# A change to a kernel

A Trainium2 kernel in Tile for eight cores. Each change is traced through the code before it is run; then its result is given, and at the end why.

## The inputs

From the reference program:

~~~python
D_MODEL = 1024
BATCH = 1
SEQ = 1024
DEPTH = 2
RMS_EPS = 1e-5
CONV_WIDTH = 4
MLSTM_HEADS = 4
MLSTM_DH = D_MODEL // (2 * MLSTM_HEADS)
MLSTM_W = MLSTM_HEADS * MLSTM_DH
MLSTM_CHUNK = 64
DIFF_HEADS = 4
DIFF_DH = D_MODEL // (4 * DIFF_HEADS)
DIFF_DV = 2 * DIFF_DH
DIFF_QK_W = DIFF_HEADS * DIFF_DH
DIFF_W = DIFF_HEADS * DIFF_DV
Q_BLOCK = 128
AB_SPLITS = (2 * MLSTM_W, MLSTM_W, MLSTM_W, MLSTM_HEADS, MLSTM_HEADS,
             2 * DIFF_QK_W, 2 * DIFF_QK_W, DIFF_W)
AB_IN = sum(AB_SPLITS)
AB_OUT_IN = MLSTM_W + DIFF_W
SSM_INNER = 2 * D_MODEL
SSM_HEADDIM = 64
SSM_HEADS = SSM_INNER // SSM_HEADDIM
SSM_STATE = 128
SSM_GROUPS = 8
SSM_HPG = SSM_HEADS // SSM_GROUPS
SSM_CONV_CH = SSM_INNER + 2 * SSM_GROUPS * SSM_STATE
SSM_IN = SSM_INNER + SSM_CONV_CH + SSM_HEADS
SSM_CHUNK = 64
D_FF = 4 * D_MODEL
kernel_name = "hybrid_mlstm_diffattn_mamba2"
~~~

The reference program's inputs, by name, type and shape, before any split over the cores:

~~~text
x: bfloat16 [1, 1024, 1024]
norm_mix_g: bfloat16 [2, 1024]
norm_mlp_g: bfloat16 [2, 1024]
ab_w_in: bfloat16 [1, 1024, 3592]
ab_conv_w: bfloat16 [1, 4, 1024]
ab_conv_b: bfloat16 [1, 1024]
ab_i_bias: bfloat16 [1, 4]
ab_f_bias: bfloat16 [1, 4]
ab_mnorm_g: bfloat16 [1, 512]
ab_lam_q1: bfloat16 [1, 64]
ab_lam_k1: bfloat16 [1, 64]
ab_lam_q2: bfloat16 [1, 64]
ab_lam_k2: bfloat16 [1, 64]
ab_dnorm_g: bfloat16 [1, 512]
ab_w_out: bfloat16 [1, 1024, 1024]
ssm_w_in: bfloat16 [1, 1024, 6176]
ssm_conv_w: bfloat16 [1, 4, 4096]
ssm_conv_b: bfloat16 [1, 4096]
ssm_dt_bias: bfloat16 [1, 32]
ssm_a_log: bfloat16 [1, 32]
ssm_d: bfloat16 [1, 32]
ssm_norm_g: bfloat16 [1, 2048]
ssm_w_out: bfloat16 [1, 2048, 1024]
mlp_w1: bfloat16 [2, 1024, 4096]
mlp_w2: bfloat16 [2, 4096, 1024]
final_g: bfloat16 [1024]
~~~

## The kernel

This version passes the check below. Parts that the changes do not touch are left out, as marked.

~~~python
import math
import ml_dtypes
import numpy as np
from concourse import bass, mybir
P = 128
BF = mybir.dt.bfloat16
F32 = mybir.dt.float32
A = mybir.ActivationFunctionType
O = mybir.AluOpType
AX = mybir.AxisListType
D = 1024
HT = 512
EPS = 1e-5
# ... lines 14 to 17 left out
LN_SET = "natural_log_exp_and_others"
# ... lines 19 to 36 left out
R_MQ, R_MK, R_MBQ, R_MBK, R_MG, R_DG = 0, 4, 8, 9, 10, 11
# ... lines 38 to 40 left out
class Net:
# ... lines 42 to 54 left out
    def after(self, inst, prev, sync=False):
# ... lines 56 to 62 left out
    def log1p_exp(self, out, x):
        nc = self.nc
        nc.scalar.preload_act_table_set(LN_SET)
        nc.scalar.activation(out, x, A.Exp)
        nc.scalar.activation(out, out, A.Ln, bias=self.one)
    def load_inputs(self):
# ... lines 69 to 76 left out
        nc.scalar.preload_act_table_set(LN_SET)
# ... lines 78 to 99 left out
        src = ins["ab_w_in"][0].rearrange("(k p) c -> p k c", p=P)
        base = pid * P + (pid // 4) * 1544
        nc.sync.dma_start(out=wab[:, :, 512:520], in_=src[:, :, 2048:2056])
        nc.sync.dma_start(out=wab[:, :, 384:512], in_=src[:, :, bass.ds(h4 * P + 1536, P)])
        for j in (2, 0, 1):
            nc.sync.dma_start(out=wab[:, :, P * j:P * j + P], in_=src[:, :, bass.ds(base + 512 * j, P)])
# ... lines 106 to 114 left out
        s.dma_start(out=early[R_MG:R_MG + 1, :], in_=ins["ab_mnorm_g"][0:1, hs])
# ... lines 116 to 132 left out
    def late_loads(self):
# ... lines 134 to 136 left out
        def row(r, src, n=1):
            self.after(s.dma_start(out=late[r - L0:r - L0 + n, :], in_=src), g)
# ... lines 139 to 166 left out
    def load_w1(self, l):
        self.w1[l] = self.cst.tile([P, 8, 512], BF, name="w1", tag="w1")
        src = self.ins["mlp_w1"][l].rearrange("(k p) c -> p k c", p=P)
        for j in range(4):
            self.chain(self.nc.sync.dma_start(out=self.w1[l][:, 2 * j:2 * j + 2, :], in_=src[:, 2 * j:2 * j + 2, :]))
    def load_spill(self):
        nc, w2, src = self.nc, self.w2[1], self.ins["mlp_w2"][1]
# ... lines 174 to 179 left out
        for k, t in enumerate(spots, 16):
            rows = src[P * k:P * k + P, :]
# ... lines 182 to 189 left out
    def load_ring(self, src, n, first=0):
        out = []
        for k in range(first, first + n):
            t = self.wpool.tile([P, D], BF, name="wr", tag="wr")
            self.chain(self.nc.sync.dma_start(out=t[:], in_=src[P * k:P * k + P, :]))
            out.append(t)
        return out
    def prep(self):
        nc, cst, wk = self.nc, self.cst, self.wk
        self.epsc = cst.tile([P, 4], F32, name="epsc")
        nc.vector.memset(self.epsc[:, 0:1], EPS)
# ... lines 201 to 209 left out
        for _ in range(3):
# ... lines 211 to 216 left out
        st = cst.tile([P, 5, 2], F32, name="st0")
        jk = wk.tile([P, D], BF, name="jkx", tag="dT", bufs=2)
        pts = {}
        def stat(i):
            nc.scalar.activation(jk[:], xs[i][:], A.Square, accum_out=st[:, i, 0:1])
            nc.scalar.activation(st[:, i, 1:2], st[:, i, 0:1], A.Ln, scale=1.0 / D, bias=self.eps)
            nc.scalar.activation(st[:, i, 1:2], st[:, i, 1:2], A.Exp, scale=-0.5)
        def scale(i):
# ... lines 225 to 229 left out
        def evac(i):
            p3 = pts[i][:].rearrange("p (k t) -> p k t", k=8)
            if i < 4:
# ... lines 233 to 236 left out
                for k in range(n, 8):
                    nc.scalar.activation(h0a[:, k, P * i:P * i + P], p3[:, k, :], A.Copy, scale=gcol[:, k:k + 1])
# ... lines 239 to 242 left out
        scale(0)
# ... lines 244 to 248 left out
        scale(1)
# ... lines 250 to 252 left out
        scale(2)
# ... lines 254 to 256 left out
        scale(4)
# ... lines 258 to 260 left out
        scale(3)
# ... lines 262 to 284 left out
    def own_rows(self):
        nc = self.nc
        px = self.pj(BF, D)
        for k in range(8):
            nc.tensor.transpose(px[:, P * k:P * k + P], self.xo[:, P * k:P * k + P], self.ident)
        p3 = px[:].rearrange("p (k t) -> p k t", k=8)
        for h in range(2):
            nc.scalar.copy(self.xres[h][:], p3[:, :, 64 * h:64 * h + 64])
# ... lines 293 to 298 left out
    def col(self, r):
        return self.ecols[:, r:r + 1] if r < L0 else self.lcols[:, r - L0:r - L0 + 1]
    def scale_w1(self, l, ks, eng):
        for k in ks:
            eng.tensor_scalar(
                self.w1[l][:, k, :], self.w1[l][:, k, :],
                self.col((R_GM0, R_GM1)[l] + k), None, op0=O.mult)
# ... lines 306 to 308 left out
    def send_ag(self, src, dst):
        s = self.next_sem()
        inc = self.cc.remote_dma_broadcast_einops(dst[:], src[:], remote_sem=s, repeat="R p k t -> S p k R t")
        self.cc.wait_inc(s, inc, acquire=[dst[:]])
        return dst
    def send_a2a(self, src, dst):
        s = self.next_sem()
        inc = self.cc.remote_dma_broadcast_einops(dst, src, remote_sem=s, rearrange="R p S f -> S p R f")
# ... lines 317 to 333 left out
        nc.vector.memset(self.raw[1][:, 0:3], 0.0)
        nc.vector.memset(self.vext[:, :, 128:129], 1.0)
        nc.vector.memset(self.pre[:, 0:1], 0.0)
    def mlstm_setup2(self):
        nc, pool = self.nc, self.mx
        h4 = self.pid % 4
        self.gb = pool.tile([P, 2], F32, name="gb")
        nc.vector.tensor_copy(self.gb[:, 0:1], self.small[:, bass.ds(h4, 1)])
        nc.vector.tensor_copy(self.gb[:, 1:2], self.small[:, bass.ds(h4 + 4, 1)])
        self.mdiag = pool.tile([P, 10, P], BF, name="mdiag")
        for j in range(10):
            nc.vector.tensor_scalar(self.mdiag[:, j, :], self.ident, self.col(R_MQ + j), None, op0=O.mult)
    def m_values(self, hf, st, b):
        nc, wk = self.nc, self.wk
        ev = self.h0[hf]
        nb = 4 * hf
        if b == 0:
            st["og", hf] = wk.tile([P, 4, P], F32, name="og", tag="th", bufs=2)
        pv = self.pn() if hf == 0 and b == 3 else self.pj()
        for k in range(8):
            self.mm(pv[:, 0:258], ev[:, k, 2 * b:2 * b + 2, :].rearrange("p r t -> p (r t)"),
                    self.wab[:, k, 256:514], k == 0, k == 7)
        nc.vector.tensor_copy(st["G"][:, :, nb + b:nb + b + 1], pv[:, 256:258].unsqueeze(2))
        nc.vector.tensor_copy(self.vext[:, nb + b, 0:128], pv[:, 0:128])
        nc.scalar.copy(st["og", hf][:, b, :], pv[:, 128:256])
    def s8(self, st, name):
        st[name] = self.wk.tile([P, 8], F32, name=name, tag=f"{name}8")
        return st[name]
    def m_gate1(self, st):
        nc = self.nc
        G = st["G"]
        f1 = self.s8(st, "f1")
        nc.vector.tensor_scalar(f1[:], G[:, 1, :], self.gb[:, 1:2], None, op0=O.add)
        na = self.s8(st, "na")
        nc.vector.scalar_tensor_tensor(na[:], f1[:], -1.0, f1[:], op0=O.mult, op1=O.min)
        nc.scalar.activation(na[:], na[:], A.Exp)
        nc.scalar.activation(na[:], na[:], A.Ln, bias=self.one)
        lf = self.s8(st, "lf")
        nc.vector.scalar_tensor_tensor(lf[:], f1[:], 0.0, na[:], op0=O.min, op1=O.subtract)
        nc.vector.tensor_tensor_scan(self.pre[:, 1:9], lf[:], self.zero.broadcast_to([P, 8]),
                                     self.pre[:, 0:1], op0=O.add, op1=O.add)
    def m_gate2(self, st):
        nc, wk = self.nc, self.wk
        pF = self.ps()
        self.mm(pF[:, 0:8], self.f_upper[:], st["lf"][:], True, False)
        self.mm(pF[:, 0:8], self.f_ones[:], self.pre[:, 0:8], False, True)
        F = self.s8(st, "F")
        nc.vector.tensor_copy(F[:], pF[:, 0:8])
        nc.vector.scalar_tensor_tensor(self.u[:], st["G"][:, 0, :], self.gb[:, 0:1], F[:], op0=O.add, op1=O.subtract)
        for hf in range(2):
            st["du", hf] = du = wk.tile([P, 4, P], F32, name="du", tag="du", bufs=2)
            for b in range(4):
                c = 4 * hf + b
                nc.vector.tensor_scalar(du[:, b, :], self.f_ident[:], self.u[:, c:c + 1], None, op0=O.mult)
        nc.vector.tensor_scalar(self.ub[:], self.u[:], LN_SCALE, None, op0=O.add)
    def m_gate3(self, hf, st):
        nc = self.nc
        pU = self.ps()
        self.mm(pU[:], self.f_ones[:], st["du", hf][:].rearrange("p b t -> p (b t)"), True, True)
        init = 0.0 if hf == 0 else self.Mb[0][:, 511:512]
        nc.vector.tensor_tensor_scan(self.Mb[hf][:], pU[:], self.zero.broadcast_to([P, HT]), init,
                                     op0=O.max, op1=O.max)
    def m_diag(self, hf, st):
        nc, wk = self.nc, self.wk
        u = self.u[:, 4 * hf:4 * hf + 4]
        dd = wk.tile([P, 4, P], F32, name="dd", tag="du", bufs=2)
        Mb3 = self.Mb[hf][:].rearrange("p (b t) -> p b t", b=4)
        nc.vector.tensor_tensor(dd[:], Mb3, u.unsqueeze(2).broadcast_to([P, 4, P]), op=O.subtract)
        nc.vector.tensor_scalar(dd[:], dd[:], 0.0, None, op0=O.max)
        st["ed", hf] = ed = wk.tile([P, 4, P], BF, name="ed", tag=f"ed{hf}")
        nc.scalar.activation(ed[:], dd[:], A.Exp, scale=-1.0, bias=self.lnsc)
    def m_mask(self, hf, st):
        ed = st["ed", hf]
        self.nc.gpsimd.tensor_tensor(ed[:], ed[:], self.upper.unsqueeze(1).broadcast_to([P, 4, P]), op=O.mult)
    def m_last(self, hf, st):
        nc = self.nc
        if "md" not in st:
            self.s8(st, "md")
        md = st["md"]
        for b in range(4):
# ... lines 414 to 425 stand in the diff
        st["go", hf] = go = self.wk.tile([P, 4, P], BF, name="go", tag=f"go{hf}")
        nc.scalar.activation(og[:], og[:], A.Tanh, scale=0.5)
        nc.gpsimd.tensor_scalar(go[:], og[:], 0.5, 0.5, op0=O.mult, op1=O.add)
    def m_proj(self, hf, qi):
        t0 = HT * hf
        ps = self.project(self.h0[hf], self.wab, P * qi)
        self.nc.scalar.copy(self.raw[qi][:, 3 + t0:3 + t0 + HT], ps[:])
    def m_conv(self, hf, qi):
        nc = self.nc
        t0 = HT * hf
        pc = self.pj()
        for j in range(4):
            self.mm(pc[:], self.mdiag[:, 4 * qi + j, :], self.raw[qi][:, t0 + j:t0 + j + HT], j == 0, False)
        self.mm(pc[:], self.mdiag[:, 8 + qi, :], self.one_row[:], False, True)
        th = self.wk.tile([P, HT], F32, name="th", tag="th", bufs=2)
        nc.scalar.activation(th[:], pc[:], A.Tanh, scale=0.5)
        nc.vector.scalar_tensor_tensor(self.qk[qi][:, t0:t0 + HT], th[:], 1.0, pc[:], op0=O.add, op1=O.mult)
    def m_exp(self, hf, st, js):
        nc, wk = self.nc, self.wk
        for j in js:
            e0 = max(j - 4 * hf + 1, 0) * P
            if e0 == HT:
                continue
            E = self.evB[1 - hf][:, j].rearrange("p r t -> p (r t)")
            nc.scalar.activation(E[:, e0:HT], self.Mb[hf][:, e0:HT], A.Exp, scale=-1.0, bias=self.ub[:, j:j + 1])
            st["E", hf, j] = E
    def m_score(self, hf, st, j):
        nc, wk = self.nc, self.wk
        t0 = HT * hf
        jb = j - 4 * hf
        c0 = max(jb, 0) * P
        e0 = max(jb + 1, 0) * P
        pS = self.ps()
        self.mm(pS[:, c0:HT], self.qk[1][:, P * j:P * j + P], self.qk[0][:, t0 + c0:t0 + HT], True, True)
        if j % 2 == 0:
            st["ptp"] = wk.tile([P, 2, HT], BF, name="ptp", tag=f"pb{j // 2 % 2}", bufs=2)
        pt = st["ptp"][:, j % 2, :]
        if e0 < HT:
            nc.vector.tensor_tensor(pt[:, e0:HT], pS[:, e0:HT], st["E", hf, j][:, e0:HT], op=O.mult)
        if jb >= 0:
            nc.vector.tensor_tensor(pt[:, c0:e0], pS[:, c0:e0], st["ed", hf][:, jb, :], op=O.mult)
        st.setdefault(("PT", hf), []).append(pt)
    def m_pv(self, hf, st):
        nc, wk = self.nc, self.wk
        nb = 4 * hf
        st["pN", hf] = pN = [self.pn(), self.pn()]
        ss = wk.tile([P, 4], F32, name="ss", tag=f"ss{hf}")
        junk = wk.tile([P, P], BF, name="jk", tag="jk")
        st["m", hf] = m = wk.tile([P, 4], F32, name="m", tag=f"m{hf}")
        for i in range(2):
            for b in (2 * i, 2 * i + 1):
                dst = pN[i][:, 129 * (b % 2):129 * (b % 2) + 129]
                for j in range(nb + b + 1):
                    self.mm(dst, st["PT", hf][j][:, P * b:P * b + P], self.vext[:, j, :], j == 0, j == nb + b)
            den = pN[i][:, 0:258].rearrange("p (b c) -> p b c", c=129)[:, :, 128]
            for c in (2 * i, 2 * i + 1):
                nc.scalar.activation(junk[:], pN[i][:, 129 * (c % 2):129 * (c % 2) + 128], A.Square,
                                     accum_out=ss[:, c:c + 1])
            mi = m[:, 2 * i:2 * i + 2]
            nc.scalar.activation(mi, den, A.Square)
# ... lines 486 to 512 stand in the diff
            self.m_values(0, st, b)
        self.early_cols()
        self.mlstm_setup2()
        for b in range(4):
            self.m_values(1, st, b)
# ... lines 518 to 523 stand in the diff
        self.m_sig(1, st)
        self.m_conv(0, 0)
        self.m_gate3(0, st)
        self.m_conv(0, 1)
        self.m_diag(0, st)
        self.m_exp(0, st, range(4))
        self.m_mask(0, st)
# ... lines 531 to 560 stand in the diff
        for _ in mo:
            pass
    def diff_lam(self):
        nc, pool = self.nc, self.mx
        pr = pool.tile([P, 2, 64], F32, name="lampr")
        nc.vector.tensor_tensor(pr[:, 0, :], self.lam4[:, 0, :], self.lam4[:, 1, :], op=O.mult)
        nc.vector.tensor_tensor(pr[:, 1, :], self.lam4[:, 2, :], self.lam4[:, 3, :], op=O.mult)
        s2 = pool.tile([P, 2], F32, name="lams2")
        nc.vector.tensor_reduce(s2[:], pr[:], axis=AX.X, op=O.add)
        nc.scalar.activation(s2[:], s2[:], A.Exp)
        self.nlam = pool.tile([P, 1], F32, name="nlam")
        nc.vector.tensor_tensor(self.nlam[:], s2[:, 1:2], s2[:, 0:1], op=O.subtract)
        nc.vector.tensor_scalar(self.nlam[:], self.nlam[:], -LAM_INIT, None, op0=O.add)
    def d_proj(self, hf, qi):
        nc = self.nc
        t0 = HT * hf
        dst = (self.QA, self.KA)[qi]
        ps = self.project(self.h0[hf], self.wab, P * qi)
        k = -0.125 if qi == 0 else 1.0
        nc.scalar.activation(dst[0][0:64, t0:t0 + HT], ps[0:64, :], A.Copy, scale=k)
        nc.vector.tensor_scalar(dst[1][0:64, t0:t0 + HT], ps[64:128, :], k, None, op0=O.mult)
    def d_values(self, hf):
        ev = self.h0[hf]
        nb = 4 * hf
        for i in range(2):
            pv = self.pj()
            for b in range(2):
                t = 2 * i + b
                for k in range(8):
                    self.mm(pv[:, P * b:P * b + P], ev[:, k, 2 * t:2 * t + 2, :].rearrange("p r t -> p (r t)"),
                            self.wab[:, k, 256:384], k == 0, k == 7)
            self.nc.scalar.copy(self.vext[:, nb + 2 * i:nb + 2 * i + 2, 0:128],
                                pv[:, 0:256].rearrange("p (b e) -> p b e", b=2))
            yield
    def d_mm(self, st, g, m):
        nc, wk = self.nc, self.wk
        ps = self.psum.tile([P, D], F32, name="sc", tag="sc", bufs=2)
        nm = wk.tile([P, 2], F32, name="nm", tag="nm", bufs=4)
        o = 0
        for i, blk in enumerate(g):
            nk = (blk + 1) * P
            for c in range(0, nk, HT):
                n = min(HT, nk - c)
                last = c + n == nk
                self.mm(ps[:, o + c:o + c + n], self.QA[m][0:66, P * blk:P * blk + P],
                        self.KA[m][0:66, c:c + n], True, not last)
                if last:
                    self.mm(ps[:, o + nk - P:o + nk], self.ident, self.future, False, True)
            nc.vector.tensor_reduce(nm[:, i:i + 1], ps[:, o:o + nk], axis=AX.X, op=O.min)
            o += nk
        st["sc", g, m] = ps, nm
    def d_exp(self, st, g, m):
        nc, wk = self.nc, self.wk
        ps, nm = st["sc", g, m]
        pb = wk.tile([P, D], BF, name=f"pb{m}", tag=f"pb{m}", bufs=2)
        l1 = wk.tile([P, 2], F32, name="l", tag="l", bufs=4) if m else None
        o = 0
        for i, blk in enumerate(g):
            nk = (blk + 1) * P
            l = l1[:, i:i + 1] if m else st["l0"][:, blk:blk + 1]
            nc.scalar.activation(pb[:, o:o + nk], ps[:, o:o + nk], A.Exp, scale=-1.0, bias=nm[:, i:i + 1],
                                 accum_out=l)
            o += nk
        st["P", g, m] = pb
        st["l1", g] = l1
    def d_coef(self, st, g):
        nc, wk = self.nc, self.wk
        n = len(g)
        b0 = min(g)
        rl = wk.tile([P, 2], F32, name="rl", tag="rl", bufs=2)
        nc.vector.reciprocal(rl[:, 0:n], st["l1", g][:, 0:n])
        cc = wk.tile([P, 2], F32, name="cc", tag="cc", bufs=2)
        nc.vector.tensor_scalar(cc[:, 0:n], st["l0"][:, b0:b0 + n], self.nlam[:], None, op0=O.mult)
        for i, blk in enumerate(g):
            st["dg", blk] = dg = wk.tile([P, P], BF, name="dg", tag="dg", bufs=2)
            nc.vector.tensor_scalar(dg[:], self.ident, cc[:, blk - b0:blk - b0 + 1], rl[:, i:i + 1],
                                    op0=O.mult, op1=O.mult)
    def d_turn_mm(self, st, g):
        P0, P1 = st["P", g, 0], st["P", g, 1]
        tiles = []
        o = 0
        for blk in g:
            tiles += [(blk, o + P * j) for j in range(blk + 1)]
            o += (blk + 1) * P
        pds = []
        for c in range(0, len(tiles), 4):
            pd = self.pj()
            for i, (blk, a) in enumerate(tiles[c:c + 4]):
                sl = slice(a, a + P)
                self.mm(pd[:, P * i:P * i + P], P0[:, sl], self.ident, True, False)
                self.mm(pd[:, P * i:P * i + P], P1[:, sl], st["dg", blk][:], False, True)
            pds.append((pd, P * c, P * len(tiles[c:c + 4])))
        st["pd", g] = pds
    def d_turn_copy(self, st, g):
        nc, wk = self.nc, self.wk
        dT = wk.tile([P, D], BF, name="dT", tag="dT", bufs=2)
        for gi, (pd, c, n) in enumerate(st["pd", g]):
            if gi == 0:
                nc.scalar.copy(dT[:, c:c + n], pd[:, 0:n])
            else:
                nc.vector.tensor_copy(dT[:, c:c + n], pd[:, 0:n])
        st["dT", g] = dT
    def d_pv(self, st, g):
        nc = self.nc
        pN = self.pj()
        o = 0
        for i, blk in enumerate(g):
            for j in range(blk + 1):
                self.mm(pN[:, P * i:P * i + P], st["dT", g][:, o:o + P], self.vext[:, j, 0:128], j == 0, j == blk)
                o += P
        for i, blk in enumerate(g):
            junk = self.wk.tile([P, P], BF, name="jk", tag="jk")
            nc.scalar.activation(junk[:], pN[:, P * i:P * i + P], A.Square, accum_out=st["ss"][:, blk:blk + 1])
            if len(g) == 1:
                st["hr", blk] = hr = st["hrt", blk // 4][:, blk % 4, :]
# ... lines 676 to 687 stand in the diff
    def d_hm(self, st, hm, blks):
        for blk in blks:
            self.nc.vector.tensor_scalar(hm[:, blk % 4, :], st["hr", blk], st["q"][:, blk:blk + 1], 1.0 - LAM_INIT,
                                         op0=O.mult, op1=O.mult)
    def d_send(self, hf, hm):
        nc = self.nc
        pT = self.pj(BF, D)
        for b in range(4):
            nc.tensor.transpose(pT[:, P * b:P * b + P], hm[:, b, :], self.ident)
        nc.scalar.activation(self.mo[hf], pT[:, 0:HT], A.Copy, scale=self.col(R_DG))
    def diff_arm(self):
        wk = self.wk
        st = {}
        st["l0"] = wk.tile([P, 8], F32, name="l0a", tag="l0a")
        st["ss"] = wk.tile([P, 8], F32, name="dss", tag="dss")
        for h in range(2):
            st["hrt", h] = wk.tile([P, 4, P], F32, name="hr", tag="du", bufs=2)
# ... lines 705 to 720 stand in the diff
        self.diff_lam()
        for i in range(n):
# ... lines 723 to 729 stand in the diff
            self.d_exp(st, gs[i], 1)
            if i > 0:
                self.d_turn_copy(st, gs[i - 1])
            if i + 1 < n:
# ... lines 734 to 744 stand in the diff
        self.d_send(1, hm)
        hm = wk.tile([P, 4, P], BF, name="hm", tag="hm")
        self.d_hm(st, hm, (2, 3, 0, 1))
        self.d_send(0, hm)
    def send_mo(self, hf):
        self.send_a2a(self.mo[hf].rearrange("p (s f) -> p s f", s=8), self.mrecv[hf][:])
    def mixer0(self):
        tc = self.tc
        nc = self.nc
        mx = self.mx
        self.vext = mx.tile([P, 8, 129], BF, name="vext")
        self.pre = mx.tile([P, 9], F32, name="pre")
        self.u = mx.tile([P, 8], F32, name="u")
        self.ub = mx.tile([P, 8], F32, name="ub")
        self.Mb = [mx.tile([P, HT], F32, name=f"Mb{j}") for j in range(2)]
        with tc.If(self.pid < 4) as c:
            with self.banked("pm", 3, 3, 2) as self.psum:
                self.mlstm_arm()
        with c.Else():
            with self.banked("pd", 0, 4, 0) as self.psum:
                self.diff_arm()
        self.send_mo(0)
        self.send_mo(1)
    def out_proj0(self, hf):
        mr = self.mrecv[hf]
        return self.out_proj(hf, self.w_out0, lambda k: mr[:, k, :], 8, self.xres[hf], 0)
    def out_proj(self, hf, w, rhs_k, nk, xin, l):
        return self.out_proj_evac(self.out_proj_mm(w, rhs_k, nk), hf, xin, l)
    def out_proj_mm(self, w, rhs_k, nk, ds=range(8), ps=None):
        ps = ps or self.ps()
        for d in ds:
            for k in range(nk):
                self.mm(ps[:, 64 * d:64 * d + 64], w[k][:, P * d:P * d + P], rhs_k(k), k == 0, k == nk - 1)
        return ps
    def out_proj_send(self, ps, hf, xin, l):
        nc, act = self.nc, self.act
        p3 = ps[:].rearrange("p (d t) -> p d t", d=8)
        xb = act.tile([P, 8, 64], BF, name=f"xb{l}_{hf}", tag=f"xb{hf}")
        nc.vector.tensor_tensor(xb[:], p3, xin[:], op=O.add)
        self.send_ag(xb, self.ev1[l][hf])
    def out_proj_keep(self, ps, hf, xin, l):
        x1 = self.act.tile([P, 8, 64], F32, name=f"x1{l}_{hf}", tag=f"x1{hf}")
        self.nc.vector.tensor_tensor(x1[:], ps[:].rearrange("p (d t) -> p d t", d=8), xin[:], op=O.add)
        return x1
    def out_proj_evac(self, ps, hf, xin, l):
        self.out_proj_send(ps, hf, xin, l)
        return self.out_proj_keep(ps, hf, xin, l)
    def square(self, x):
        sq = self.act.tile([P, 8, 64], BF, name="sqx", tag="sqx", bufs=2)
        self.nc.scalar.activation(sq[:], x[:], A.Square)
        return sq
    def sumsq(self, sq):
        ps = self.ps()
        for d in range(8):
            self.mm(ps[:, 0:64], self.ones, sq[:, d, :], d == 0, d == 7)
        return ps
    def mlp_s1(self, l, hf):
        nc, act = self.nc, self.act
        ev = self.ev1[l][hf]
        hid = act.tile([P, 8, 4, 64], BF, name="hid", tag=f"hid{hf}")
        for f in range(4):
            ps = self.pj()
            for k in range(8):
                self.mm(ps[:], self.w1[l][:, k, P * f:P * f + P], self.rhs(ev, k), k == 0, k == 7)
            r = act.tile([P, HT], BF, name="rl", tag="rl", bufs=2)
            nc.scalar.activation(r[:], ps[:], A.Relu)
            r3 = r[:].rearrange("p (s t) -> p s t", s=8)
            nc.vector.tensor_tensor(hid[:, :, f, :], r3, r3, op=O.mult)
            if f < 3:
                yield
        self.send_a2a(hid[:].rearrange("p s f t -> p s (f t)"), self.hrecv[l][hf][:])
    def mlp_rr(self, sq):
        nc = self.nc
        pss = self.sumsq(sq)
        rr = self.act.tile([P, 64], F32, name="rr", tag="rr", bufs=2)
        nc.vector.tensor_scalar(rr[:], pss[:, 0:64], 1.0 / D, EPS, op0=O.mult, op1=O.add)
        nc.vector.reciprocal(rr[:], rr[:])
        return rr
    def mlp_s2(self, l, hf, x1, rr, out):
        nc, act = self.nc, self.act
# ... lines 825 to 835 left out
        x2 = act.tile([P, 8, 64], F32, name=f"x2{l}_{hf}", tag=f"x2{hf}")
        nc.vector.tensor_tensor(x2[:], p3, rr[:].unsqueeze(1).broadcast_to([P, 8, 64]), op=O.mult)
        nc.vector.tensor_tensor(x2[:], x2[:], x1[:], op=O.add)
        out.append(x2)
    def rstd(self, sq):
# ... lines 841 to 843 left out
        nc.scalar.activation(rs[:], pss[:, 0:64], A.Ln, scale=1.0 / D, bias=self.eps)
        nc.scalar.activation(rs[:], rs[:], A.Exp, scale=-0.5)
# ... lines 846 to 852 left out
    def ssm_load(self):
        nc, ins, cst, pid = self.nc, self.ins, self.cst, self.pid
        w = self.sp.tile([P, 8, 772], BF, name="wss", tag="wss")
        src = ins["ssm_w_in"][0].rearrange("(k p) c -> p k c", p=P)
        self.chain(nc.sync.dma_start(out=w[:, :, 0:256], in_=src[:, :, bass.ds(pid * 256, 256)]))
        self.chain(nc.sync.dma_start(out=w[:, :, 256:260], in_=src[:, :, bass.ds(pid * 4 + 6144, 4)]))
        self.chain(nc.sync.dma_start(out=w[:, :, 260:516], in_=src[:, :, bass.ds(pid * 256 + 2048, 256)]))
        self.chain(nc.sync.dma_start(out=w[:, :, 516:644], in_=src[:, :, bass.ds(pid * 128 + 4096, 128)]))
        self.chain(nc.sync.dma_start(out=w[:, :, 644:772], in_=src[:, :, bass.ds(pid * 128 + 5120, 128)]))
        self.wss = w
    def ssm_scale(self):
        for k in range(8):
            self.nc.vector.tensor_scalar(self.wss[:, k, :], self.wss[:, k, :], self.col(R_GX1 + k), None, op0=O.mult)
    def ssm_setup(self):
        nc, sp = self.nc, self.sp
        self.sdiag = sp.tile([P, 20, P], BF, name="sdiag")
        for j in range(20):
            nc.vector.tensor_scalar(self.sdiag[:, j, :], self.ident, self.col(R_ST + j), None, op0=O.mult)
        sm = self.small
        self.Aneg = sp.tile([P, 4], F32, name="Aneg")
        nc.scalar.activation(self.Aneg[:], sm[:, 12:16], A.Exp)
# ... lines 874 to 887 left out
    def ssm_begin(self, sts):
# ... lines 889 to 893 left out
        for hf, st in enumerate(sts):
            c = slice(4 * hf, 4 * hf + 4)
# ... lines 896 to 900 left out
    def ssm_z(self, hf, st):
        nc = self.nc
        ev = self.ev2[hf]
        for c in range(4):
# ... lines 905 to 909 left out
            nc.vector.tensor_tensor(self.dt[:, 4 * hf + c, :], pz[:, 256:260], self.small[:, 8:12], op=O.add)
            yield
    def ssm_dt(self, hf):
        nc = self.nc
        c = slice(4 * hf, 4 * hf + 4)
        dt, na, dA, dh, dl = (t[:, c, :] for t in (self.dt, self.na, self.dA, self.dh, self.dl))
        nc.vector.scalar_tensor_tensor(na, dt, -1.0, dt, op0=O.mult, op1=O.min)
        if hf == 1:
            nc.scalar.preload_act_table_set(LN_SET)
        nc.scalar.activation(na, na, A.Exp)
        nc.scalar.activation(na, na, A.Ln, bias=self.one)
        nc.scalar.preload_act_table_set(EXP_SET)
        nc.vector.scalar_tensor_tensor(dt, dt, 0.0, na, op0=O.max, op1=O.add)
# ... lines 923 to 926 left out
    def ssm_ex(self, hf):
# ... lines 928 to 931 left out
        self.nc.scalar.activation(self.ex[:, :, 4 * hf:4 * hf + 4, :].rearrange("p a c h -> p a (c h)"),
                                  pe[:, 0:48].rearrange("p (a n) -> p a n", a=3), A.Exp)
    def keep_warm(self, n):
        pw = self.pj()
        for _ in range(n):
# ... lines 937 to 942 left out
    def silu(self, dst, src):
# ... lines 944 to 948 left out
        self.nc.scalar.activation(th[:], src, A.Tanh, scale=0.5)
        self.nc.vector.scalar_tensor_tensor(dst, th[:], 1.0, src, op0=O.add, op1=O.mult)
# ... lines 951 to 965 left out
    def ssm_seg(self, c, st):
# ... lines 967 to 971 left out
        self.nc.scalar.activation(dec[:].rearrange("p h t -> p (h t)"), pseg[:], A.Exp)
    def ssm_chunks(self, hf, st):
        nc, sk = self.nc, self.sk
        xc, zs, ex, dth, ss = (st[n] for n in ("xc", "zs", "ex", "dth", "ss"))
        cs = [slice(P * c, P * c + P) for c in range(4)]
# ... lines 977 to 995 left out
        nc.scalar.activation(BT[:], pxb[:, 0:HT], A.Copy, scale=0.25)
# ... lines 997 to 1015 left out
        for c in range(4):
            Sb.append(self.Sb)
            if not (hf == 1 and c == 3):
                src = pl[c // 2][:, 256 * (c % 2):256 * (c % 2) + 256].rearrange("p (h e) -> p h e", h=4)
                old, new = self.S
                for h in range(4):
                    nc.vector.scalar_tensor_tensor(new[:, h, :], old[:, h, :], ex[2][:, c, h:h + 1], src[:, h, :],
                                                   op0=O.mult, op1=O.add)
# ... lines 1024 to 1031 left out
        py = []
# ... lines 1033 to 1045 left out
        def evac(q):
# ... lines 1047 to 1063 left out
            nc.vector.tensor_tensor(y2[:, c0:], y2[:, c0:], py[q][:, c0:], op=O.add)
# ... lines 1065 to 1068 left out
        def root(q):
            p = slice(2 * q, 2 * q + 2)
            nc.vector.tensor_scalar(q2[:, p], ss[:, p], 1.0 / 256, 4.0 * EPS, op0=O.mult, op1=O.add)
            nc.gpsimd.tensor_tensor(q2[:, p], q2[:, p], self.neghalf[:, p], op=O.pow)
        def scale(q):
            for c in (2 * q, 2 * q + 1):
                nc.vector.tensor_scalar(yz[:, c, :], yz[:, c, :], q2[:, c:c + 1], None, op0=O.mult)
        def turn(q):
            if q == 0:
                st["pT"] = self.ps(BF, D)
            pT = st["pT"]
            for c in (2 * q, 2 * q + 1):
                for i in range(2):
                    nc.tensor.transpose(pT[:, HT * i + P * c:HT * i + P * c + P], yz[:, c, P * i:P * i + P],
                                        self.ident)
            for i in range(2):
                o = HT * i + 256 * q
                src = pT[:, o:o + 256].rearrange("p (s t) -> p s t", s=4)
                nc.scalar.activation(so[:, 4 * q:4 * q + 4, i, :], src, A.Copy, scale=self.col(R_SG + i))
        for fn, q in ((evac, 0), (squares, 0), (evac, 1), (root, 0), (squares, 1), (root, 1), (scale, 0),
                      (scale, 1), (turn, 0), (turn, 1)):
# ... lines 1090 to 1092 left out
    def final(self, hf, x1, rr):
# ... lines 1094 to 1109 left out
        for a, b in ((0, 8),) if hf == 0 else ((0, 4), (4, 6), (6, 7), (7, 8)):
# ... lines 1111 to 1126 left out
            nc.vector.tensor_tensor(x[:, a:b, :], x[:, a:b, :], x1[:, a:b, :], op=O.add)
# ... lines 1128 to 1131 left out
            if n > 1:
                sm = self.sk.tile([P, 2, 64], BF, name="sm4", tag="cbm" if a else "BT")
                with nc.allow_low_precision("each partial sum is rounded like its terms"):
                    nc.vector.tensor_reduce(sm[:], sq[:, a:b].rearrange("p d c t -> p c t d"), axis=AX.X, op=O.add)
# ... lines 1136 to 1141 left out
        nc.scalar.activation(q[:], pss[:, 0:1], A.Ln, scale=1.0 / D, bias=self.eps)
        nc.scalar.activation(q[:], q[:], A.Exp, scale=-0.5)
# ... lines 1144 to 1159 left out
    def run(self):
# ... lines 1161 to 1165 left out
        ):
# ... lines 1167 to 1174 left out
            self.mo = [self.mo2[:, j, :] for j in range(2)]
# ... lines 1176 to 1194 left out
    def back(self):
# ... lines 1196 to 1204 left out
        for hf in range(2):
            for i, _ in enumerate(self.mlp_s1(0, hf)):
# ... lines 1207 to 1213 left out
        for _ in self.mlp_s2(0, 0, x1[0], rr[0], x2):
            pass
        nc.scalar.preload_act_table_set(LN_SET)
        sq2 = [self.square(x2[0])]
        for i, _ in enumerate(self.mlp_s2(0, 1, x1[1], rr[1], x2)):
# ... lines 1219 to 1235 left out
        for i, _ in enumerate(self.ssm_z(0, sA)):
# ... lines 1237 to 1240 left out
        A_, B_ = (lambda: next(ca, None)), (lambda: next(cb, None))
# ... lines 1242 to 1262 left out
        next(zb)
        A_()
        next(zb)
        A_()
        next(zb)
        next(zb)
# ... lines 1269 to 1301 left out
        def op1_mm(hf, ds=range(8), ps=None):
# ... lines 1303 to 1314 left out
        for _ in range(4):
            B_()
        self.keep_warm(8)
        for _ in range(5):
# ... lines 1319 to 1321 left out
        next(s1)
# ... lines 1323 to 1325 left out
        for _ in cb:
            pass
        next(s1)
        rr = [self.mlp_rr(sq3[0])]
        for _ in s1:
# ... lines 1331 to 1334 left out
        for _ in range(4):
            next(fin[0])
        for i, _ in enumerate(self.mlp_s1(1, 1)):
            if i == 1:
                rr.append(self.mlp_rr(sq3[1]))
        nc.scalar.preload_act_table_set(LN_SET)
        for _ in range(4):
            next(fin[0])
        fin.append(self.final(1, x3[1], rr[1]))
        next(fin[1])
        for _ in fin[0]:
            pass
        for _ in fin[1]:
# ... lines 1348 to 1350 left out
~~~

## The check

Each version is built for the chip and then run in the instruction-level simulator with its race detector on. The run must end, and the outputs must be finite and agree with the reference within bounds. A version can fail by a data race, a semaphore race, a deadlock, NaN or inf, wrong values, a read of memory that it has not written, or a refusal by the build. The simulator fills memory that was never written with NaN and refuses most reads of bytes that still belong to an earlier tile. Tile gives a tile its slot at its first write; tiles of one tag take their slots in the order in which the code first writes them, while other ready work may be reordered; a deadlock over slots is found when the kernel is built.

## Change 1, to the kernel above

~~~diff
--- before.py
+++ after.py
@@ -414,12 +414,15 @@
             junk = self.wk.tile([P, P], BF, name="jkf", tag="jkf", bufs=2)
             nc.vector.scalar_tensor_tensor(junk[:], self.Mb[hf][:, P * b:P * b + P], 1.0, self.f_ident[:],
                                            op0=O.mult, op1=O.mult, accum_out=md[:, 4 * hf + b:4 * hf + b + 1])
-    def m_gate4(self, st):
-        nc = self.nc
-        ng = self.s8(st, "ng")
-        nc.vector.tensor_tensor(ng[:], st["F"][:], st["md"][:], op=O.add)
-        nc.vector.tensor_scalar(ng[:], ng[:], -1.0, 40.0, op0=O.mult, op1=O.min)
-        nc.scalar.activation(ng[:], ng[:], A.Exp, scale=2.0)
+    def m_gate4(self, hf, st):
+        nc = self.nc
+        if "ng" not in st:
+            self.s8(st, "ng")
+        sl = slice(4 * hf, 4 * hf + 4)
+        ng = st["ng"][:, sl]
+        nc.vector.tensor_tensor(ng, st["F"][:, sl], st["md"][:, sl], op=O.add)
+        nc.vector.tensor_scalar(ng, ng, -1.0, 40.0, op0=O.mult, op1=O.min)
+        nc.scalar.activation(ng, ng, A.Exp, scale=2.0)
     def m_sig(self, hf, st):
         nc = self.nc
         og = st["og", hf]
@@ -486,27 +489,26 @@
             nc.vector.tensor_tensor(mi, mi, st["ng"][:, nb + 2 * i:nb + 2 * i + 2], op=O.max)
             nc.vector.scalar_tensor_tensor(mi, mi, EPS * P, ss[:, 2 * i:2 * i + 2], op0=O.mult, op1=O.add)
             yield
-    def m_out(self, hf, st):
+    def m_out(self, hf, st, groups=((0, 1), (2, 3))):
         nc = self.nc
         m = st["m", hf]
         hm = self.wk.tile([P, 4, P], BF, name="hm", tag="hm")
         pT = self.ps(BF, D)
-        for i in range(2):
-            mi = m[:, 2 * i:2 * i + 2]
+        for g in groups:
+            mi = m[:, g[0]:g[-1] + 1]
             nc.scalar.activation(mi, mi, A.Ln, scale=1.0 / P)
             nc.scalar.activation(mi, mi, A.Exp, scale=-0.5)
-            for b in (2 * i, 2 * i + 1):
-                src = st["pN", hf][i][:, 129 * (b % 2):129 * (b % 2) + 128]
+            for b in g:
+                src = st["pN", hf][b // 2][:, 129 * (b % 2):129 * (b % 2) + 128]
                 nc.vector.scalar_tensor_tensor(hm[:, b, :], src, m[:, b:b + 1], st["go", hf][:, b, :],
                                                op0=O.mult, op1=O.mult)
             yield
-            for b in (2 * i, 2 * i + 1):
+            for b in g:
                 nc.tensor.transpose(pT[:, P * b:P * b + P], hm[:, b, :], self.ident)
-            nc.scalar.activation(self.mo[hf][:, 256 * i:256 * i + 256], pT[:, 256 * i:256 * i + 256], A.Copy,
-                                 scale=self.col(R_MG))
+            sl = slice(P * g[0], P * g[-1] + P)
+            nc.scalar.activation(self.mo[hf][:, sl], pT[:, sl], A.Copy, scale=self.col(R_MG))
     def mlstm_arm(self):
         st = {}
-        self.nc.scalar.preload_act_table_set(LN_SET)
         st["G"] = self.wk.tile([P, 2, 8], F32, name="G", tag="G8")
         self.mlstm_setup()
         for b in range(4):
@@ -518,6 +520,7 @@
         self.m_gate1(st)
         self.m_proj(0, 0)
         self.nc.scalar.preload_act_table_set(EXP_SET)
+        self.own_rows()
         self.m_gate2(st)
         self.m_proj(0, 1)
         self.m_sig(0, st)
@@ -531,30 +534,36 @@
         self.m_gate3(1, st)
         self.m_proj(1, 0)
         self.m_last(0, st)
-        self.m_exp(1, st, range(4))
-        for j in range(4):
+        self.m_gate4(0, st)
+        for j in range(3):
             self.m_score(0, st, j)
         self.m_proj(1, 1)
+        self.m_conv(1, 0)
+        self.m_score(0, st, 3)
+        self.m_exp(1, st, range(2))
+        self.m_conv(1, 1)
         self.m_diag(1, st)
         self.m_mask(1, st)
-        self.m_conv(1, 0)
-        self.m_exp(1, st, range(4, 8))
-        self.m_last(1, st)
-        self.m_gate4(st)
-        self.m_conv(1, 1)
+        self.m_exp(1, st, range(2, 8))
+        self.m_score(1, st, 0)
+        self.m_score(1, st, 1)
         for _ in self.m_pv(0, st):
             pass
         self.nc.scalar.preload_act_table_set(LN_SET)
-        for j in range(4):
-            self.m_score(1, st, j)
-        self.own_rows()
+        self.m_score(1, st, 2)
+        self.m_score(1, st, 3)
+        mo = self.m_out(0, st, (range(4),))
+        next(mo)
+        self.m_last(1, st)
+        self.m_gate4(1, st)
         self.m_score(1, st, 4)
-        for _ in self.m_out(0, st):
+        self.m_score(1, st, 5)
+        for _ in mo:
             pass
-        for j in range(5, 8):
-            self.m_score(1, st, j)
         pv, mo = self.m_pv(1, st), self.m_out(1, st)
         next(pv)
+        self.m_score(1, st, 6)
+        self.m_score(1, st, 7)
         next(mo)
         next(pv)
         next(mo)
@@ -676,12 +685,12 @@
                 nc.scalar.copy(hr, pN[:, 0:P])
             else:
                 st["hr", blk] = pN[:, P * i:P * i + P]
+    def d_norm_pre(self, st):
+        st["q"] = self.wk.tile([P, 8], F32, name="dq", tag="dq")
+        self.nc.vector.scalar_tensor_tensor(st["q"][:], st["l0"][:], EPS * P, st["l0"][:], op0=O.mult, op1=O.mult)
     def d_norm(self, st, a, b):
-        nc, wk = self.nc, self.wk
-        if "q" not in st:
-            st["q"] = wk.tile([P, 8], F32, name="dq", tag="dq")
-        q, l0 = st["q"][:, a:b], st["l0"][:, a:b]
-        nc.vector.scalar_tensor_tensor(q, l0, EPS * P, l0, op0=O.mult, op1=O.mult)
+        nc = self.nc
+        q = st["q"][:, a:b]
         nc.vector.tensor_tensor(q, q, st["ss"][:, a:b], op=O.add)
         nc.scalar.activation(q, q, A.Ln, scale=1.0 / P)
         nc.scalar.activation(q, q, A.Exp, scale=-0.5)
@@ -705,16 +714,13 @@
         va, vb = self.d_values(0), self.d_values(1)
         gs = [(3,), (2,), (7,), (6,), (5,), (4,), (1, 0)]
         n = len(gs)
-        fill = {0: lambda: (next(va, None), self.d_proj(1, 0)),
-                1: lambda: self.d_proj(1, 1),
-                2: lambda: next(vb),
-                3: lambda: next(vb)}
+        fill = {0: lambda: self.d_proj(1, 0), 1: lambda: self.d_proj(1, 1)}
+        spare = {0: va, 1: va, 2: vb, 3: vb}
         def first(i):
             self.d_mm(st, gs[i], 0)
         self.d_proj(0, 0)
         self.d_proj(0, 1)
         self.own_rows()
-        next(va)
         first(0)
         self.d_exp(st, gs[0], 0)
         self.early_cols()
@@ -723,7 +729,7 @@
             self.d_mm(st, gs[i], 1)
             if i in fill:
                 fill[i]()
-            if i > 1:
+            if i > 1 and i + 1 < n:
                 self.d_pv(st, gs[i - 2])
             if i > 0:
                 self.d_turn_mm(st, gs[i - 1])
@@ -734,11 +740,15 @@
                 first(i + 1)
                 self.d_exp(st, gs[i + 1], 0)
             self.d_coef(st, gs[i])
+            if i in spare:
+                next(spare[i], None)
+        self.d_pv(st, gs[n - 3])
+        self.d_turn_mm(st, gs[n - 1])
+        self.d_norm_pre(st)
+        self.d_turn_copy(st, gs[n - 1])
         self.d_pv(st, gs[n - 2])
-        self.d_turn_mm(st, gs[n - 1])
-        self.d_turn_copy(st, gs[n - 1])
+        self.d_pv(st, gs[n - 1])
         self.d_norm(st, 2, 8)
-        self.d_pv(st, gs[n - 1])
         hm = wk.tile([P, 4, P], BF, name="hm", tag="hm")
         self.d_hm(st, hm, range(4, 8))
         self.d_norm(st, 0, 2)
~~~

### Trace

1. Hunks in order.
- `m_gate4(hf, st)`: tile `ng` (eight columns) is now filled four columns at a time.
- `m_out(..., groups)`: touches `m`, `hm`, `pN`, `pT` and `mo`, and the grouping becomes a parameter.
- `mlstm_arm`: the first `preload_act_table_set(LN_SET)` goes. `own_rows` (one `pj` bank, `xres`) moves to just after the EXP_SET preload. The tail reorders `m_score`, `m_exp`, `m_conv`, `m_last`, `m_gate4`, `m_pv` and `m_out`, touching tags `pb0`, `pb1`, `th`, `du`, `hm` and the `ps`, `pj`, `pn` banks.
- `d_norm_pre`: tile `dq` is written whole, and `d_norm` adds to it, then runs Ln and Exp on it.
- `diff_arm`: `fill` and `spare` move the value projections; the last trip omits `d_pv`, which moves behind the loop; the tail is reordered (`dT`, `pj`, `ss`).

2. Does split `ng` leave unwritten columns to a reader? `m_gate4(0)` reads `st["F"][:, 0:4]`, which `m_gate2` wrote eight wide, and `md[:, 0:4]`, whose columns `m_last(0, st)` wrote through `accum_out=md[:, 4 * hf + b:...]` just before. `m_pv(0)` reads `ng[:, 0:2]` and then `ng[:, 2:4]`. `m_gate4(1)` follows `m_last(1, st)`, and `m_pv(1)` first runs at `next(pv)`, later still. The name is allocated once, under `if "ng" not in st`. Every column has its writer first.

3. `m_out` with `(range(4),)`: `g[0]` is 0 and `g[-1]` is 3, so `mi = m[:, 0:4]`. The loop over `m_pv(0, st)` has finished, so all four are set. Source `pN[b // 2]` gives banks 0,0,1,1 and offsets 0,129,0,129, the same as the old indexing. The slice is 0:512 of `mo` and of `pT` (1024 bf16, one 2 KiB bank). With the default groups, slices are 0:256 and 256:512 as before. The new form is equivalent.

4. Score operands. `m_score(0, j)` needs E for j = 0, 1, 2 (`e0` = 128, 256, 384) and `ed` for hf 0; `m_exp(0, st, range(4))` and `m_mask(0, st)` precede it. `m_score(0, 3)` has e0 = 512 and reads only `ed`. For hf 1, `m_score(1, 0)` reads `qk[0][:, 512:1024]`, written by `m_conv(1, 0)`, itself after `m_proj(1, 0)`. `qk[1]` columns 512 and up are first read at j = 4, after `m_conv(1, 1)`, which follows `m_proj(1, 1)`. E comes from `range(2)` and then `range(2, 8)`; j = 7 has e0 = 512 and is skipped on both sides. `Mb[1]` exists since `m_gate3(1, st)`. Each operand has its producer ahead of it.

5. Does the shared `st["ptp"]` get mixed up when pair (2,3) of hf 0 is split? Between `m_score(0, st, 2)` and `m_score(0, st, 3)` stand only `m_proj(1, 1)` and `m_conv(1, 0)`, neither of which touches `ptp`. The append order is 0..3 for hf 0 and 0..7 for hf 1, so `PT[j]` is the right entry.

6. `pb0` slots (bufs=2): hf0 pair 0-1, hf1 pair 0-1, hf1 pair 4-5. The third needs the first released, whose last reader is `m_pv(0)`, earlier than `m_score(1, st, 4)`. `pb1`: hf0 2-3, hf1 2-3, hf1 6-7; again the third comes after `m_pv(0)`. No write in code order waits on a later release.

7. `m_pv(1)` now starts before scores 6 and 7. Its first half takes b = 0, 1 and `range(nb + b + 1)`, at most j = 5; list length is then 6. After `m_score(1, st, 6)` and `7` the second half takes j up to 7. That is exactly enough.

8. `pn` has two slots (`banked("pm", 3, 3, 2)`, if the arguments are ps, pj, pn counts; the body is left out). `pN` of hf 1 needs both banks of hf 0. Their last readers are the four multiplies done by the first `next(mo)`, well before `next(pv)`. `pT` is first written at the transposes, after `m_score(1, st, 5)`, and copied out at once, so `ps` holds no long-lived tile across the scores. In the hf 1 tail `pT` is first written at the second `next(mo)`, after scores 6 and 7, and no `ps` request follows in the printed lines.

9. Accumulation bits: the Trainium skill's PSUM page says a first matmul clears bits over its whole bank and quadrants. Groups for b = 0 and 1 share a bank, but each runs j to completion before the next starts, and scores 6 and 7 go to other tiles' banks. Nothing is open when a clear comes.

10. Tags `du` and `th`. `dd` of hf 1 takes the slot of `du` hf 1, last read in `m_gate3(1)`, which is earlier. `og` of both halves is done at `m_sig(1)`, before any `th` of `m_conv`. These hold.

11. Activation sets. The skill's ScalarE page says a missing function gives wrong results silently, but that the back end normally inserts loads. `load_inputs` preloads LN_SET; whether left-out lines change it before the arm is not printed. `m_gate1` uses Exp and Ln, both in that set. `m_gate4(1)` uses Exp under LN_SET, which has exp. All four Tanh convolutions precede the second LN_SET preload.

12. `own_rows` earlier: it reads `xo` and `ident`, writes `xres`, and takes one `pj` bank that its own two copies free. The mLSTM arm's next `pj` users follow in order. The diff arm already calls it about as early. `scalar.copy` is the skill's filler function, present in every set. Allocation of `xres` is left out.

13. E sits in `evB[0]` for hf 1, last read by `m_score(1, 6)`, now later. It is still inside the `tc.If`, and `send_mo` follows the block. A peer's later broadcast into such a buffer goes through `acquire=[dst[:]]`; what `evB` aliases is left out.

14. Diff values: each `next` does two blocks. Ends of trips 0 and 1 write `vext` 0-1 and 2-3; trips 2 and 3 write 4-5 and 6-7. First use: trip 2, `d_pv(gs[0])`, block 3, j 0..3, present. Trip 4, `d_pv(gs[2])`, block 7, j 0..7, present. `fill[1]` writes KA's second half in trip 1 before `first(2)`, which is block 7; `fill[0]` wrote QA's.

15. Tail: trip 6 skips `d_pv(gs[4])` and does turn and copy for gs[5]. `dT` (bufs=2) then holds gs[4] and gs[5]; gs[3] was read at trip 5. `d_pv(gs[n - 3])` is gs[4], and it precedes `d_turn_copy(gs[6])`, which reuses that slot. Then gs[5] and gs[6] are consumed, so all seven groups are done once. `dg` for blocks 1 and 0 needs those of gs[4] and gs[5], both read already.

16. `pj` with four slots: gs[5] needs two, copied; gs[4] one, copied to `hr`; gs[6] one, copied; pN of gs[5] one; pN of gs[6] one, held until `d_hm(..., (2, 3, 0, 1))`; `d_send(1)` one. At most two or three are live.

17. `d_norm_pre` reads all of `l0`; columns 0 and 1 come from `d_exp(gs[6], 0)` in trip 5. `d_norm(2, 8)` needs `ss` 2..7, complete after `d_pv(gs[5])`. `d_norm(0, 2)` finds `q[0:2]` prepared and not touched by the first call. Values match the old arithmetic.

18. Weighing: no fault was found. The riskiest new access is `m_pv(1)` running before scores 6 and 7; `for j in range(nb + b + 1)` caps it at j = 5. Next is the delayed `d_pv(gs[4])`, kept safe by its place before the next `d_turn_copy`. Residual doubt lies in unprinted allocations. The forecast is a pass.

Verdict before the run: it passes the check (chance of passing: 90 in 100).

### Result

The version passed the check.

## Why change 1 passed

A near version read memory that it had not written, or went out of bounds:

~~~text
concourse.bass_interp.WorkerFailure: Worker process crashed during simulation: 5 (exit code 1), 6 (exit code 1), 7 (exit code 1), 8 (exit code 1)
Worker 5 raised RuntimeError: Attempt to read data for sbuf tensor vext_382 (id: 83) accessed memory that's uninitialized
(The other workers' errors are in this exception's `raised`, and on stderr.)
~~~

From that version to this one:

~~~diff
--- before.py
+++ after.py
@@ -716,5 +716,5 @@
         n = len(gs)
         fill = {0: lambda: self.d_proj(1, 0), 1: lambda: self.d_proj(1, 1)}
-        spare = {1: va, 2: va, 3: vb, 4: vb}
+        spare = {0: va, 1: va, 2: vb, 3: vb}
         def first(i):
             self.d_mm(st, gs[i], 0)
~~~

The place that the near version broke is the differential arm's value projection, moved from before the loop and from `fill` to `spare`, which runs at the end of a trip. `d_pv(st, gs[i - 2])` stands earlier in the trip, so a `vext` block must be written by the end of the trip before.

Each `next` writes two blocks. Trip 2 runs `d_pv` for `gs[0]`, block 3, and reads `self.vext[:, j, 0:128]` for j = 0 to 3. Trip 4 runs it for block 7 and reads j = 0 to 7. With `spare = {0: va, 1: va, 2: vb, 3: vb}`, blocks 0 to 3 exist after trip 1 and blocks 4 to 7 after trip 3, in each case one trip before the first need.

The near version had `{1: va, 2: va, 3: vb, 4: vb}`. At trip 2 only blocks 0 and 1 were written; blocks 2 and 3 came after the read. Its message names uninitialised `vext_382`, and the four crashed workers fit the `Else` arm. The first bad blocks are therefore likely 2 and 3; the message gives no index. Blocks 6 and 7 would also have been late at trip 4 (not run).

The rule comes from the check's text and the message: memory must be written before it is read.

The trace in hindsight. The forecast was right. Step 14 decided it: it walked the four `next` calls and found blocks 0 to 3 ready for trip 2 and 0 to 7 for trip 4, and a recount agrees. No forecast of a hazard proved false, but step 13 leans on `acquire=[dst[:]]` wrongly: by it this core's later accesses of the buffer wait for the count, and it does not hold back a peer's push while E is still being read. Step 18 named `m_pv(1)` as the riskiest access and did not list `vext`, though the near run failed there.

Steps 8 (the `banked` counts), 11 (the table set before the arm), 12 (where `xres` is allocated) and 13 (what `evB` aliases) rested partly on left-out lines. The pass settles for the simulator that the slots, banks and buffers behind steps 8, 12 and 13 do not fail this check; it settles nothing about the chip.

To carry over. When a producer split by `yield` moves to the end of a pipelined loop's trip, count per trip which blocks exist before the consumer earlier in that trip reads them, here `vext` against `d_pv`.
